# A change to a kernel

A Trainium2 kernel in Tile. Each change is traced through the code before it is run; then its result is given, and at the end why.

## The inputs

From the reference program:

~~~python
D_MODEL = 1024
BATCH = 1
SEQ = 512
DEPTH = 2
GRID_W = 64
CTX_LEN = 256
EPS = 1e-6
LN_EPS = 64e-5
MIX_W = D_MODEL
CHUNK = 128
A_GROUPS = 4
A_WIDTH = MIX_W // 2
A_GDIM = A_WIDTH // A_GROUPS
B_HEAD = 64
B_WIDTH = MIX_W // 2
B_HEADS = B_WIDTH // B_HEAD
DECAY_LORA = 64
AAA_LORA = 64
GATE_LORA = 128
C_WIDTH = MIX_W
C_HEADS = 4
C_HEAD = C_WIDTH // C_HEADS
QKV_BLOCK = 4
C_CHUNK = 128
D_FF = 2816
N_EVEN = (DEPTH + 1) // 2
N_ODD = DEPTH // 2
AB_IN = 2 * A_WIDTH + 3 * B_WIDTH + 2 * DECAY_LORA + 2 * AAA_LORA + GATE_LORA
C_IN = 2 * C_WIDTH + 4 * C_HEADS
kernel_name = 'hybrid_gmlp_rwkv7_mlstm_dit_block'
_first_inputs = setup_inputs
_narrow_inputs = setup_inputs
~~~

The reference program's inputs, by name, type and shape:

~~~text
x: float32 [1, 512, 1024]
c: float32 [1, 1024]
ctx: float32 [1, 256, 1024]
c_ctx: float32 [1024]
ada_w: float32 [2, 1024, 6144]
ada_b: float32 [2, 6144]
norm_mix_pre: float32 [2, 1024]
norm_mix_post: float32 [2, 1024]
norm_ffn_pre: float32 [2, 1024]
norm_ffn_post: float32 [2, 1024]
ffn_up: float32 [2, 1024, 5632]
ffn_conv: float32 [2, 3, 3, 2816]
ffn_conv_b: float32 [2, 2816]
ffn_down: float32 [2, 2816, 1024]
ab_w_in: float32 [1, 1024, 2944]
ab_w_out: float32 [1, 1024, 1024]
a_ws: float32 [1, 4, 128, 128]
a_bs: float32 [1, 4, 128]
a_gv: float32 [1, 4, 128]
b_shift: float32 [1, 3, 1536]
b_w0: float32 [1, 2, 512]
b_w_up: float32 [1, 2, 64, 512]
b_a0: float32 [1, 2, 512]
b_a_up: float32 [1, 2, 64, 512]
b_g_up: float32 [1, 128, 512]
b_kk: float32 [1, 512]
b_ka: float32 [1, 512]
b_rk: float32 [1, 8, 64]
b_ln_g: float32 [1, 8, 64]
b_ln_b: float32 [1, 8, 64]
c_w_in: float32 [1, 1024, 2064]
c_w_out: float32 [1, 1024, 1024]
c_conv: float32 [1, 3, 1024]
c_conv_b: float32 [1, 1024]
c_wq: float32 [1, 256, 4, 4]
c_wk: float32 [1, 256, 4, 4]
c_wv: float32 [1, 256, 4, 4]
c_bi: float32 [1, 2, 4]
c_bf: float32 [1, 2, 4]
c_norm: float32 [1, 4, 256]
c_skip: float32 [1, 1024]
~~~

## The kernel

This version passes the check below. Parts that the changes do not touch are left out, as marked.

~~~python
import math
from contextlib import ExitStack
import numpy as np
import concourse.bass as bass
import concourse.tile as tile
from concourse import mybir
F32 = mybir.dt.float32
F32R = mybir.dt.float32r
AF = mybir.ActivationFunctionType
ALU = mybir.AluOpType
PSUM = bass.MemoryType.PSUM
DRAM = bass.MemoryType.DRAM
P = 128
D = 1024
KT = 8
T = 768
TC = 256
TL = 512
EPS = 1e-6
LN_EPS = 64e-5
NH = 22
EH = math.exp(-0.5)
class _Cols:
    def __init__(self):
        self.n = 0
        self.at = {}
    def add(self, name, k):
        self.at[name] = (self.n, k)
        self.n += k
PC = _Cols()
# ... lines 31 to 43 left out
PF = _Cols()
# ... lines 45 to 47 left out
PM = _Cols()
# ... lines 49 to 53 left out
CC = _Cols()
# ... lines 55 to 57 left out
def build(tc, *args, **kw):
    with ExitStack() as ctx:
        _build(ctx, tc, *args, **kw)
def _build(ctx, tc, xall, par, cst, ada_w, w_in, w_out, ffn_up, ffn_down, lora, wsT, a_bs, c_in, c_gate, c_out, selc, mneg, parf, parm, out, dbg=None, upto=None):
    nc = tc.nc
    dbg = dbg or {}
    def dump(name, ap):
        if name in dbg:
            nc.sync.dma_start(dbg[name], ap)
    cp = ctx.enter_context(tc.tile_pool(name="const", bufs=1))
    dr = ctx.enter_context(tc.tile_pool(name="dram", bufs=1, space=DRAM))
    sm = ctx.enter_context(tc.tile_pool(name="small", bufs=1))
    class psm:
        pool, bufs, alias = None, {}, {}
    def bank(name, tag="pj"):
        tag = psm.alias.get(tag, tag)
        return psm.pool.tile([P, 512], F32, tag=tag, name=name, bufs=psm.bufs[tag])
    def psum_pool(stack, name, **bufs):
        psm.pool = stack.enter_context(tc.tile_pool(name=name, bufs=1, space=PSUM))
        psm.bufs = bufs
    par_s = cp.tile([P, PC.n], F32, name="par_s")
    nc.scalar.dma_start(par_s, par)
    cst_s = cp.tile([P, CC.n], F32, name="cst_s")
    nc.scalar.dma_start(cst_s, cst)
    def pc(name, i=0, n=1):
        o, k = PC.at[name]
        return par_s[:, o + i:o + i + n]
    def cc(name):
        o, k = CC.at[name]
        return cst_s[:, o:o + k]
    ident = cc("ident")
    eps_t = cp.tile([P, 4], F32, name="eps_t")
# ... lines 90 to 93 left out
        pool, raw, hi, lo = None, 2, 2, 2
    def load_raw(src, name):
        raw = strm.pool.tile([P, 1024], F32, tag="raw", name=f"raw_{name}", bufs=strm.raw)
        nc.sync.dma_start(raw, src)
        return raw
    def load_w(src, name):
        raw = load_raw(src, name)
        hi = strm.pool.tile([P, 1024], F32R, tag="hi", name=f"hi_{name}", bufs=strm.hi)
        lo = strm.pool.tile([P, 1024], F32R, tag="lo", name=f"lo_{name}", bufs=strm.lo)
        nc.scalar.activation(hi, raw, AF.Copy)
        nc.vector.tensor_tensor(lo, raw, hi.bitcast(F32), ALU.subtract)
        return hi, lo
    def split(h, hi, lo):
        nc.vector.tensor_copy(hi, h)
        nc.vector.tensor_tensor(lo, h, hi.bitcast(F32), ALU.subtract)
    mm = nc.tensor.matmul
    V = nc.vector
    A = nc.scalar
    G = nc.gpsimd
    silu = cp.tile([P, KT, 32], F32, name="silu")
# ... lines 114 to 116 left out
    mod = [cp.tile([P, 2, 48], F32, name=f"mod{l}") for l in range(2)]
    def ada_gen(l, g, pool, tag, rawb, cols=1024):
        pb = bank(f"ada_{l}_{g}", tag)
        for kt in range(KT):
            for c0 in range(0, 2048, cols):
                raw = pool.tile([P, cols], F32, tag="araw", name=f"ada{l}{g}{kt}{c0}", bufs=rawb)
                nc.sync.dma_start(raw, ada_w[l, g, kt, :, c0:c0 + cols])
                for q2 in range(cols // 512):
                    q = c0 // 512 + q2
                    nc.tensor.matmul(pb[32 * q:32 * q + 32, :], silu[:, kt, :],
                                     raw[:, q2 * 512:(q2 + 1) * 512],
                                     start=(kt == 0), stop=(kt == KT - 1))
            yield
        sb = pool.tile([P, 512], F32, tag="araw", name=f"adasb_{l}_{g}", bufs=rawb)
        nc.vector.tensor_copy(sb, pb)
# ... lines 132 to 140 left out
    def ada(*args):
        for _ in ada_gen(*args):
            pass
    gsc = {}
    def scale_vec(l, which):
        t = cp.tile([P, 2, 8], F32, name=f"gsc{l}{which}")
        nm = ("mix_pre", "ffn_pre")[which] + str(l)
        mi = (1, 4)[which]
        for cnd in range(2):
            nc.vector.scalar_tensor_tensor(t[:, cnd, :], mod[l][:, cnd, mi * 8:mi * 8 + 8], 1.0,
                                           pc(nm, 0, 8), ALU.add, ALU.mult)
        gsc[(l, which)] = t
    def rstd_from(ss, name, inv_n, np_=P):
        r = sm.tile([P, 1], F32, tag="rstd", name=f"rstd_{name}", bufs=6)
        nc.gpsimd.tensor_scalar(r, ss, inv_n, EPS, ALU.mult, ALU.add)
        nc.gpsimd.tensor_tensor(r, r, eps_t[:, 2:3], ALU.pow)
        return r
    def norm_T(l, which, xt, hh, hl, pool, groups=((0, 2, 1), (2, 4, 0)), tags=("t",), inplace=False):
# ... lines 159 to 161 left out
        for i in [t0 + k for t0, nt, _ in groups for k in range(nt)]:
            ss = sm.tile([P, 1], F32, tag="ss", name=f"ss_{l}{which}{i}", bufs=6)
            xi = pool.tile([P, D], F32, tag="xn", name=f"xn_{l}{which}{i}", bufs=2 if inplace else 6)
# ... lines 165 to 170 left out
        for (t0, nt, cnd) in groups:
            for kt in range(KT):
# ... lines 173 to 176 left out
                h = pool.tile([P, 512], F32, tag="hf", name=f"hf_{l}{which}{t0}{kt}", bufs=2)
# ... lines 178 to 195 left out
    def conv3(dst, src, w0, w1, w2, n, bias=None):
        if bias is None:
            nc.scalar.activation(dst, src, AF.Copy, scale=w1)
        else:
            nc.scalar.activation(dst, src, AF.Identity, scale=w1, bias=bias)
        nc.vector.scalar_tensor_tensor(dst[:, 1:n], src[:, 0:n - 1], w0, dst[:, 1:n], ALU.mult, ALU.add)
        nc.vector.scalar_tensor_tensor(dst[:, 0:n - 1], src[:, 1:n], w2, dst[:, 0:n - 1], ALU.mult, ALU.add)
    def dump_i(dst, src):
        nc.sync.dma_start(dst, src)
    mixd = dr.tile([8, P, T], F32, name="mixd")
    rkvd = dr.tile([9, P, T], F32, name="rkvd")
    def weave(*gens):
        live = [[g, 0, n] for g, n in gens]
        while live:
            k = min(range(len(live)), key=lambda j: (live[j][1] + 0.5) / live[j][2])
            try:
                next(live[k][0])
                live[k][1] += 1
            except StopIteration:
                live.pop(k)
    def run(gen):
        for _ in gen:
            pass
    with ExitStack() as lx:
        keep = lx.enter_context(tc.tile_pool(name="keep0", bufs=1))
        sgd = keep.tile([P, T], F32, name="sgd")
        lwg = keep.tile([P, 512], F32, name="lwg")
        nc.scalar.dma_start(lwg, lora[:, 1024:1536])
        rx = ExitStack()
        hp = rx.enter_context(tc.tile_pool(name="hT0", bufs=1, side="right"))
        hh = hp.tile([P, KT, T], F32R, name="hh0")
        hl = hp.tile([P, KT, T], F32R, name="hl0")
        wkR = rx.enter_context(tc.tile_pool(name="strm0", bufs=1, side="right"))
        strm.pool, strm.raw = wkR, 3
        psum_pool(lx, "ps0", pj=2, X=2, Y=2, W=2)
        with ExitStack() as nx:
            npool = nx.enter_context(tc.tile_pool(name="nrm0", bufs=1))
            xt = []
            for i in range(6):
                xi = npool.tile([P, D], F32, tag="xt", name=f"x0_{i}", bufs=6)
# ... lines 236 to 240 left out
        wkS = lx.enter_context(tc.tile_pool(name="set3", bufs=1))
        wkP = rx.enter_context(tc.tile_pool(name="prep0", bufs=1, side="right"))
        lw = wkP.tile([P, 1024], F32, name="lw")
        nc.scalar.dma_start(lw, lora[:, 0:1024])
        wsT_s = wkR.tile([P, 512], F32, name="wsT_s")
        nc.scalar.dma_start(wsT_s, wsT)
        scm = wkP.tile([P, T], F32, name="scm")
        G.memset(scm, 1.0)
        G.memset(scm.rearrange("p (c t) -> p c t", t=64)[:, :, 0:1], 0.0)
        hw0 = wkP.tile([P, 16], F32, name="hw0")
        V.tensor_scalar(hw0[:, 0:8], pc("w0", 0, 8), 0.5, None, ALU.mult)
        V.tensor_scalar(hw0[:, 8:16], pc("a0", 0, 8), 0.5, None, ALU.mult)
        hka = wkP.tile([P, 8], F32, name="hka")
# ... lines 254 to 256 left out
        ones = wkR.tile([1, P], F32, name="ones")
# ... lines 258 to 260 left out
        twd = wkP.tile([P, T], F32, name="twd")
        adt = wkP.tile([P, T], F32, name="adt")
        prt = [0]
        def prbank(name):
            prt[0] += 1
            return bank(name, "XY"[prt[0] % 2])
        def unit(col, name):
            return proj_cm(load_w(w_in[col], f"win{col}"), hh, hl, name)
        def lora_in(i, dst, fn, sc):
            pl, pcx = unit(20 + i, f"lora{i}")
            A.activation(dst[:, 0:TC], pcx, fn, scale=sc)
            A.activation(dst[:, TC:T], pl, fn, scale=sc)
        def conv_tile(col, pool, tag, name, bufs=1):
            pl, pcx = unit(col, name)
            y = pool.tile([P, T], F32, tag=tag, name=name, bufs=bufs)
            ci = col - 8
            for (a, n, src) in ((0, TC, pcx), (TC, TL, pl)):
                conv3(y[:, a:a + n], src, pc("shift0", ci), pc("shift1", ci), pc("shift2", ci), n)
            return y
        def bcast_mm(lhsT, rhs, name, bk):
            pb = bk(f"{name}b")
            mm(pb[:, :TC], lhsT, rhs[:, 0:TC], start=True, stop=True)
            pa = bk(f"{name}a")
            mm(pa, lhsT, rhs[:, TC:T], start=True, stop=True)
            return ((slice(0, TC), pb[:, :TC]), (slice(TC, T), pa))
        def rev(ap, d):
            return ap[:, ::-1] if d else ap
        st = {}
        setd = [dr.tile([P, 9216], F32, name=f"setd{ct}") for ct in range(3)]
        SET = (("RB", 3072), ("LB", 3072), ("TT", 1536), ("vT", T), ("bv", T))
        def set_tiles(pool, ct):
            return {k: pool.tile([P, n], F32, tag=k, name=f"{k}{ct}", bufs=1) for k, n in SET}
        def set_part(ct, k):
            o = 0
            for kk_, n in SET:
                if kk_ == k:
                    return setd[ct][:, o:o + n]
                o += n
        c3 = lambda t: t.rearrange("p (c t) -> p c t", t=64)
        def prep_e(ct, kT, rT):
            s = st[ct]
            W = lambda tag, name: wkP.tile([P, T], F32, tag=tag, name=f"{name}{ct}", bufs=TMP if tag == "tmp" else 1)
# ... lines 303 to 312 left out
            A.activation(kkh, kk, AF.Copy, scale=-0.5)
            yield
            kds = s["bv"]
            RBv = s["RB"].rearrange("p (u a t) -> p u a t", a=2, t=64)
            LBv = s["LB"].rearrange("p (u a t) -> p u a t", a=2, t=64)
            for d in range(2):
                n = f"{ct}_{d}"
                r0 = 64 * d
                def up(wofs, src, nm):
                    w = lw[r0:r0 + 64, wofs + ct * 128:wofs + ct * 128 + 128]
                    pb = prbank(f"{nm}b{n}")
                    mm(pb[:, :TC], w, src[r0:r0 + 64, 0:TC], start=True, stop=True)
                    pa = prbank(f"{nm}a{n}")
                    mm(pa, w, src[r0:r0 + 64, TC:T], start=True, stop=True)
                    return pa, pb[:, :TC]
                sl_l, sl_c = (slice(TC, T), slice(0, TC)) if d == 0 else (slice(0, TL), slice(TL, T))
                zl, zc = up(0, twd, "zw")
                sg = W("tmp", f"sg{d}_")
                hb = hw0[:, d * 4 + ct:d * 4 + ct + 1]
                A.activation(sg[:, sl_c], rev(zc, d), AF.Tanh, scale=0.5, bias=hb)
                A.activation(sg[:, sl_l], rev(zl, d), AF.Tanh, scale=0.5, bias=hb)
                al, ac = up(512, adt, "za")
                a = W("tmp", f"a{d}_")
                hb = hw0[:, 8 + d * 4 + ct:8 + d * 4 + ct + 1]
                A.activation(a[:, sl_c], rev(ac, d), AF.Tanh, scale=0.5, bias=hb)
                A.activation(a[:, sl_l], rev(al, d), AF.Tanh, scale=0.5, bias=hb)
                A.activation(sg, sg, AF.Identity, bias=1.0)
                cs = W("tmp", f"cs{d}_")
                V.tensor_tensor_scan(cs, scm, sg, 0.0, ALU.mult, ALU.add)
                Pe = wkP.tile([P, 12, 65], F32, tag="Pe", name=f"Pe{n}", bufs=2)
                G.memset(Pe[:, :, 0:1], 1.0)
                A.activation(Pe[:, :, 1:65], c3(cs), AF.Exp, scale=-0.5 * EH)
                Pi = W("tmp", f"Pi{d}_")
                A.activation(Pi, cs, AF.Exp, scale=0.5 * EH)
                G.tensor_copy(s["PL"][:, d * 12:d * 12 + 12], Pe[:, :, 64])
                yield
                rb, lb = RBv[:, d * 12:d * 12 + 12], LBv[:, d * 12:d * 12 + 12]
                V.tensor_tensor(rb[:, :, 0, :], c3(rev(kk, d)), Pe[:, :, 0:64], ALU.mult)
                bt = W("tmp", f"bt{d}_")
                V.scalar_tensor_tensor(bt, a, 1.0, rev(kkh, d), ALU.add, ALU.mult)
                A.activation(a, a, AF.Identity, scale=hka[:, ct:ct + 1], bias=hka[:, 4 + ct:5 + ct])
                V.tensor_tensor(lb[0:64, :, 0, :], c3(bt)[0:64], c3(Pi)[0:64], ALU.mult)
                G.tensor_tensor(lb[64:128, :, 1, :], c3(bt)[64:128], c3(Pi)[64:128], ALU.mult)
                yield
                V.tensor_tensor(rb[:, :, 1, :], c3(rev(rT, d)), Pe[:, :, 1:65], ALU.mult)
                V.tensor_tensor(a, a, rev(kT, d), ALU.mult)
                V.tensor_tensor(lb[0:64, :, 1, :], c3(a)[0:64], c3(Pi)[0:64], ALU.mult)
                G.tensor_tensor(lb[64:128, :, 0, :], c3(a)[64:128], c3(Pi)[64:128], ALU.mult)
                if d == 0:
                    A.copy(kds, a)
                else:
                    G.tensor_tensor(kds, kds, rev(a, 1), ALU.add)
                yield
            V.scalar_tensor_tensor(kds, rT, pc("rk", ct), kds, ALU.mult, ALU.mult)
            for sl, pb in bcast_mm(B64, kds, f"bon{ct}", prbank):
                V.tensor_tensor(kds[:, sl], pb, s["vT"][:, sl], ALU.mult)
            if ct < 3:
                for k in ("vT", "bv"):
                    nc.sync.dma_start(set_part(ct, k), s[k])
            yield
        def prep_n(ct):
            s = st[ct]
            RBv = s["RB"].rearrange("p (u a t) -> p u a t", a=2, t=64)
            LBv = s["LB"].rearrange("p (u a t) -> p u a t", a=2, t=64)
            NF = wkP.tile([P, 2, 32, 32], F32, tag="NF", name=f"NF{ct}")
            G.memset(NF[:, 0, 24:32, :], 0.0)
            for g8 in range(3):
                px, py = bank(f"nx{ct}{g8}", "X"), bank(f"ny{ct}{g8}", "Y")
                for k in range(8):
                    u = g8 * 8 + k
                    mm(px[0:64, k * 64:k * 64 + 64], LBv[0:64, u, 0, :], RBv[0:64, u, 0, :], start=True, stop=True)
                    mm(py[64:128, k * 64:k * 64 + 64], LBv[64:128, u, 1, :], RBv[64:128, u, 0, :], start=True, stop=True)
                us = slice(g8 * 8, g8 * 8 + 8)
                for (pp, b0, e) in ((px, 0, A), (py, 64, V)):
                    p3 = pp.rearrange("p (u t) -> p u t", t=64)
                    cpy = e.copy if e is A else e.tensor_copy
                    cpy(NF[b0:b0 + 32, :, us, :].rearrange("p a u t -> p u a t"),
                        p3[b0:b0 + 32].rearrange("p u (a t) -> p u a t", a=2))
                    cpy(NF[b0 + 32:b0 + 64, 0, us], p3[b0 + 32:b0 + 64, :, 32:64])
                    cpy(NF[b0 + 32:b0 + 64, 1, us], p3[b0:b0 + 32, :, 32:64])
                yield
            if ct < 3:
                for k in ("RB", "LB"):
                    nc.sync.dma_start(set_part(ct, k), s[k])
            s["NF"] = NF
        def prep_t(ct):
            s = st[ct]
            NF = s["NF"]
            Ai = wkP.tile([P, 32, 32], F32, tag="Ai", name=f"Ai{ct}")
            V.transpose(Ai, NF[:, 0].rearrange("p u t -> p t u"))
            On = wkP.tile([P, 24, 32], F32, tag="On", name=f"On{ct}")
            V.transpose(On, NF[:, 1, 0:24])
            Ti = wkP.tile([P, 32, 32], F32, tag="Ti", name=f"Ti{ct}")
            G.memset(Ti, 0.0)
            G.memset(Ti.rearrange("p a b -> p (a b)")[:, 0:1024:33], 1.0)
            for s_ in range(31):
                m = 31 - s_
                tp = wkP.tile([P, 272], F32, tag="fs", name=f"fs{ct}{s_}")
                tpv = tp[:, :m * (s_ + 1)].rearrange("p (a b) -> p a b", b=s_ + 1)
                V.tensor_tensor(tpv, Ai[:, s_ + 1:32, s_:s_ + 1].to_broadcast([P, m, s_ + 1]),
                                Ti[:, s_:s_ + 1, 0:s_ + 1].to_broadcast([P, m, s_ + 1]), ALU.mult)
                V.tensor_tensor(Ti[:, s_ + 1:32, 0:s_ + 1], Ti[:, s_ + 1:32, 0:s_ + 1], tpv, ALU.add)
                if s_ % 3 == 2:
                    yield
            TW = wkP.tile([P, 2, 32, 32], F32, tag="NF", name=f"TW{ct}")
            Td, Tn = TW[:, 0], TW[:, 1]
            V.transpose(Td, Ti)
            V.transpose(Tn, Ti.rearrange("p t s -> p s t"))
            TT = c3(s["TT"])
            tdu = Td.rearrange("p t u -> p u t")
            for b0 in (0, 64):
                G.memset(TT[b0 + 32:b0 + 64, :, 0:32], 0.0)
                A.copy(TT[b0:b0 + 32, :, 0:32], tdu[b0:b0 + 32, 0:24, :])
                A.copy(TT[b0 + 32:b0 + 64, :, 32:64], tdu[b0 + 32:b0 + 64, 0:24, :])
            yield
            Wm = wkP.tile([P, 24, 32], F32, tag="Ai", name=f"Wm{ct}")
            for (u0, nu) in ((0, 16), (16, 8)):
                for b0 in (0, 64):
                    pw = prbank(f"w{ct}{u0}{b0}")
                    for k in range(nu):
                        mm(pw[b0:b0 + 32, k * 32:k * 32 + 32], On[b0 + 32:b0 + 64, u0 + k, :],
                           TT[b0 + 32:b0 + 64, u0 + k, 32:64], start=True, stop=True)
                    A.copy(Wm[b0:b0 + 32, u0:u0 + nu, :], pw[b0:b0 + 32, 0:nu * 32].rearrange("p (u t) -> p u t", t=32))
                yield
            for (u0, nu) in ((0, 16), (16, 8)):
                for b0 in (0, 64):
                    pw = prbank(f"t{ct}{u0}{b0}")
                    for k in range(nu):
                        mm(pw[b0:b0 + 32, k * 32:k * 32 + 32], Tn[b0:b0 + 32, :, u0 + k],
                           Wm[b0:b0 + 32, u0 + k, :], start=True, stop=True)
                    V.tensor_copy(TT[b0:b0 + 32, u0:u0 + nu, 32:64],
                                  pw[b0:b0 + 32, 0:nu * 32].rearrange("p (u t) -> p u t", t=32))
                yield
            if ct < 3:
                nc.sync.dma_start(set_part(ct, "TT"), s["TT"])
        def chain(ct, lane, B):
            s = st[ct]
            RBv = s["RB"].rearrange("p (u a t) -> p u a t", a=2, t=64)
            LBv = s["LB"].rearrange("p (u a t) -> p u a t", a=2, t=64)
            PL, TT, vT, bv = s["PL"], c3(s["TT"]), s["vT"], s["bv"]
            L = f"{lane}"
            ctag = "XY"[lane]
            y = B.tile([P, T], F32, tag="yy" + L, name=f"y{ct}")
            hsl = (slice(0, 64), slice(64, 128))
            us_ = lambda i: (i, 12 + (8 + i) % 12)
            nat = lambda i: slice(704 - 64 * ((8 + i) % 12), 768 - 64 * ((8 + i) % 12))
            def both(v, i, sl):
                u0, u1 = us_(i)
                return v[sl, u0:u1 + 1:u1 - u0]
            def astage(i):
                n = f"{ct}_{i}"
                us = us_(i)
                Z = B.tile([P, 2, 2, 2, 64], F32, tag="Z" + L, name=f"Z{n}", bufs=2)
                vr = B.tile([P, 64], F32, tag="vr" + L, name=f"vr{n}")
                G.tensor_copy(vr, rev(vT[:, nat(i)], 1))
                ap = (bank(f"ax{n}", "pj"), bank(f"ay{n}", "pj"))
                chunk = lambda v, d: v[:, us[d]].rearrange("p a t -> p (a t)")
                for d in range(2):
                    for h in range(2):
                        mm(ap[h][:, d * 128:d * 128 + 128], chunk(LBv, d)[hsl[h]], chunk(RBv, d)[hsl[h]], start=True, stop=True)
                for d in range(2):
                    nc.tensor.transpose(ap[0][:, 256 + d * 128:384 + d * 128], chunk(LBv, d), ident)
                    nc.tensor.transpose(ap[1][0:64, 256 + d * 128:384 + d * 128], vr if d else vT[:, i * 64:i * 64 + 64], ident)
                Am = B.tile([P, 2, 2, 128], F32, tag="Am" + L, name=f"Am{n}", bufs=2)
                Lt = B.tile([P, 2, 128], F32, tag="Lt" + L, name=f"Lt{n}", bufs=2)
                for h in range(2):
                    V.tensor_tensor(Am[:, h], ap[h][:, 0:256].rearrange("p (d t) -> p d t", d=2),
                                    maskA.unsqueeze(1).to_broadcast([P, 2, 128]), ALU.mult)
                    G.tensor_copy(Am[hsl[h], h, :, 0:64], both(RBv, i, hsl[h])[:, :, 0, :])
                A.copy(Lt, ap[0][:, 256:512].rearrange("p (d t) -> p d t", d=2))
                vps = ap[1][0:64, 256:512].rearrange("p (d c) -> p d c", d=2)
                for h in range(2):
                    A.copy(Z[hsl[1 - h], :, :, h], vps[:, :, hsl[h]].unsqueeze(1).to_broadcast([64, 2, 2, 64]))
                return Z, Am, Lt
            Z, Am, Lt = astage(0)
            for h in range(2):
                G.memset(Z[hsl[h], 0, :, h], 0.0)
            yield
            for i in range(12):
                us = us_(i)
                n = f"{ct}_{i}"
                cx, cy = bank(f"cx{n}", ctag), bank(f"cy{n}", ctag)
                cb = (cx, cy)
                for d in range(2):
                    for h in range(2):
                        mm(cx[hsl[h], d * 64:d * 64 + 64], Am[:, h, d, 0:64], Z[:, 0, d, h], start=True, stop=True)
                Q = B.tile([P, 2, 64], F32, tag="Q" + L, name=f"Q{n}", bufs=2)
                V.tensor_copy(Q, cx[:, 0:128].rearrange("p (d t) -> p d t", d=2))
                yield
                for d in range(2):
                    for h in range(2):
                        mm(cb[h][hsl[h], 128 + d * 64:192 + d * 64], TT[hsl[h], us[d], :], Q[hsl[h], d, :], start=True, stop=True)
                for h in range(2):
                    (A.copy if h else V.tensor_copy)(Z[hsl[h], 1, :, h], cb[h][hsl[h], 128:256].rearrange("p (d t) -> p d t", d=2))
                yield
                if i < 11:
                    for d in range(2):
                        for h in range(2):
                            mm(cx[hsl[h], 256 + d * 64:320 + d * 64], Lt[:, d, hsl[h]], Z[:, 1, d, h], start=True, stop=True)
                    if i:
                        S0 = B.tile([P, 2, 64], F32, tag="S0" + L, name=f"S0{n}")
                        for d in range(2):
                            for h in range(2):
                                A.activation(S0[hsl[h], d], Z[hsl[h], 0, d, h], AF.Copy, scale=PL[hsl[h], us[d]:us[d] + 1])
                    Zn, Amn, Ltn = astage(i + 1)
                    for d in range(2):
                        for h in range(2):
                            pl_ = PL[hsl[h], us[d]:us[d] + 1]
                            sp = cx[hsl[h], 256 + d * 64:320 + d * 64]
                            if i:
                                V.scalar_tensor_tensor(Zn[hsl[h], 0, d, h], sp, pl_, S0[hsl[h], d], ALU.mult, ALU.add)
                            else:
                                V.tensor_scalar(Zn[hsl[h], 0, d, h], sp, pl_, None, ALU.mult)
                yield
                for d in range(2):
                    if i:
                        for h in range(2):
                            mm(cb[h][hsl[h], 384 + d * 64:448 + d * 64], Z[hsl[h], 0, d, h], RBv[hsl[h], us[d], 1, :], start=True, stop=False)
                    for h in range(2):
                        mm(cb[h][hsl[h], 384 + d * 64:448 + d * 64], Z[:, 1, d, h], Am[:, h, d, 64:128], start=not i, stop=True)
                for d in range(2):
                    for h in range(2):
                        o = cb[h][hsl[h], 384 + d * 64:448 + d * 64]
                        yo = y[hsl[h], nat(i)][:, ::-1] if d else y[hsl[h], i * 64:i * 64 + 64]
                        if i in (0, 1, 4, 5, 6, 7):
                            (A.copy if h else V.tensor_copy)(yo, o)
                        else:
                            V.tensor_tensor(yo, yo, o, ALU.add)
                if i < 11:
                    Z, Am, Lt = Zn, Amn, Ltn
                yield
            cbank = lambda name: bank(name, ctag)
            E = lambda name: B.tile([P, T], F32, tag="ep", name=f"{name}{ct}", bufs=3)
            yc = E("yc")
            sq = E("sqy")
            for sl, pb in bcast_mm(cc("Cen"), y, f"cen{ct}", cbank):
                V.tensor_copy(yc[:, sl], pb)
                A.activation(sq[:, sl], pb, AF.Square)
            rs = E("rs")
            for sl, pb in bcast_mm(B64, sq, f"var{ct}", cbank):
                A.activation(rs[:, sl], pb, AF.Ln, scale=1.0 / 64, bias=lnb)
            A.activation(rs, rs, AF.Exp, scale=-0.5)
            V.scalar_tensor_tensor(yc, yc, pc("ln_g", ct), rs, ALU.mult, ALU.mult)
            V.scalar_tensor_tensor(yc, yc, pc("ln_b", ct), bv, ALU.add, ALU.add)
            for sl, pb in bcast_mm(lwg[:, ct * 128:ct * 128 + 128], sgd, f"g{ct}", cbank):
                V.tensor_tensor(yc[:, sl], pb, yc[:, sl], ALU.mult)
            nc.sync.dma_start(mixd[4 + ct], yc)
        def sgu(g):
            pl, pcx = unit(g, f"u{g}")
            ug = wkR.tile([P, T], F32, tag="ug", name=f"ug{g}", bufs=1)
            A.activation(ug[:, 0:TC], pcx, AF.Gelu_apprx_tanh)
            A.activation(ug[:, TC:T], pl, AF.Gelu_apprx_tanh)
            yield
            pl, pcx = unit(4 + g, f"vg{g}")
            vg = wkR.tile([P, T], F32, tag="vg", name=f"vg{g}", bufs=1)
            A.activation(vg[:, 0:TC], pcx, AF.Gelu_apprx_tanh)
            A.activation(vg[:, TC:T], pl, AF.Gelu_apprx_tanh)
            ab = wkR.tile([1, P], F32, tag="abs", name=f"abs{g}", bufs=2)
            nc.sync.dma_start(ab, a_bs[:, g * 128:g * 128 + 128])
            yield
            pbs = bank(f"pbs{g}", "W")
            mm(pbs[:, :P], ones, ab, start=True, stop=True)
            bsb = wkR.tile([P, P], F32, tag="bsb", name=f"bsb{g}")
            V.tensor_copy(bsb, pbs[:, :P])
            for (t0, nt) in ((0, 2), (2, 4)):
                pt = bank(f"vt{g}{t0}", "W")
                for i in range(nt):
                    tk = t0 + i
                    nc.tensor.transpose(pt[:, i * 128:i * 128 + 128], vg[:, tk * 128:tk * 128 + 128], ident)
                vns = []
                for i in range(nt):
                    tk = t0 + i
                    ss = sm.tile([P, 1], F32, tag="ss", name=f"sgss{g}{tk}", bufs=6)
                    vn = wkR.tile([P, P], F32, tag="vn", name=f"vn{g}{tk}", bufs=5)
                    A.activation(vn, pt[:, i * 128:i * 128 + 128], AF.Square, accum_out=ss)
                    r = rstd_from(ss, f"sg{g}{tk}", 1.0 / 128)
                    V.tensor_scalar(vn, pt[:, i * 128:i * 128 + 128], r, None, ALU.mult)
                    vns.append(vn)
                pz = bank(f"pz{g}{t0}", "W")
                for i in range(nt):
                    mm(pz[:, i * 128:i * 128 + 128], vns[i], wsT_s[:, g * 128:g * 128 + 128], start=True, stop=True)
                w = nt * 128
                o = vg[:, t0 * 128:t0 * 128 + w]
                ugs = ug[:, t0 * 128:t0 * 128 + w]
                V.scalar_tensor_tensor(o.rearrange("p (a q) -> p a q", q=128),
                                       pz[:, 0:w].rearrange("p (a q) -> p a q", q=128), pc("a_gv", g),
                                       bsb.unsqueeze(1).to_broadcast([P, nt, 128]),
                                       ALU.mult, ALU.add)
                V.tensor_tensor(ugs, o, ugs, ALU.mult)
                yield
            nc.sync.dma_start(mixd[g], ug)
        def ada_job(jobs, pool, rawb):
            for (l, g) in jobs:
                yield from ada_gen(l, g, pool, "W", rawb)
        def krv(ct):
            out = []
            for c0, tag in ((12, "kT"), (8, "rT"), (16, "vT")):
                out.append(conv_tile(c0 + ct, wkS if tag == "vT" else wkP, tag, f"{tag}{ct}"))
                yield
            st[ct] = {"vT": out[2], "k": out[0], "r": out[1]}
        def chained(*gens):
            for g in gens:
                yield from g
        def start_prep(ct):
            PLt = keep.tile([P, 24], F32, name=f"PL{ct}")
            st[ct]["PL"] = PLt
            for k, n in SET:
                if k != "vT":
                    st[ct][k] = wkS.tile([P, n], F32, tag=k, name=f"{k}{ct}")
            return prep_e(ct, st[ct]["k"], st[ct]["r"])
        TMP = 5
        for i, (dst, fn, sc) in enumerate(((twd, AF.Tanh, 1.0), (adt, AF.Copy, 1.0), (sgd, AF.Tanh, 0.5))):
            lora_in(i, dst, fn, sc)
        V.tensor_scalar(sgd, sgd, 0.5, 0.5, ALU.mult, ALU.add)
        run(krv(0))
        for ct in range(4):
            weave((chained(start_prep(ct), prep_n(ct)), 11), *([(sgu(ct), 4)] if ct < 3 else []))
            weave((prep_t(ct), 15), (krv(ct + 1), 3) if ct < 3 else (sgu(3), 4))
        rx.close()
        cx1 = ExitStack()
        sb = {2: lx.enter_context(tc.tile_pool(name="set2", bufs=1))}
        B = lx.enter_context(tc.tile_pool(name="chain0", bufs=1))
        sb[1] = sb[0] = lx.enter_context(tc.tile_pool(name="set1", bufs=1))
        order = ("RB", "LB", "vT", "TT", "bv")
        def load_set(ct, pool, sfx):
            for k in order:
                n = dict(SET)[k]
                t = pool.tile([P, n], F32, tag=k + sfx, name=f"{k}r{ct}")
                nc.sync.dma_start(t, set_part(ct, k))
                st[ct][k] = t
        load_set(2, sb[2], "")
        load_set(1, sb[1], "")
        weave((chain(3, 0, B), 50), (chain(2, 1, B), 50), (ada_job([(0, 1), (0, 2)], B, 2), 16))
        load_set(0, wkS, "") if False else load_set(0, sb[0], "b")
        weave((chain(1, 0, B), 50), (chain(0, 1, B), 50), (ada_job([(1, 0), (1, 1), (1, 2)], B, 2), 24))
        if upto == "mix":
            return
    def gate_bcast(l, which, cnd, pool, name, tag):
        gcol = (2, 5)[which]
        nm = ("mix_post", "ffn_post")[which] + str(l)
        gg = sm.tile([P, 8], F32, tag="gg", name=f"gg_{name}", bufs=2)
        V.tensor_tensor(gg, mod[l][:, cnd, gcol * 8:gcol * 8 + 8], pc(nm, 0, 8), ALU.mult)
        gb = pool.tile([P, D], F32, tag="gb", name=f"gb_{name}", bufs=2)
        for hf in range(2):
            pb = bank(f"gbp_{name}{hf}", tag)
            for k in range(4):
                dg = pool.tile([P, P], F32, tag="dg", name=f"dg_{name}{hf}{k}", bufs=2)
                V.tensor_scalar(dg, ident, gg[:, hf * 4 + k:hf * 4 + k + 1], None, ALU.mult)
                mm(pb[:, k * 128:k * 128 + 128], cc("ones"), dg, start=True, stop=True)
            A.copy(gb[:, hf * 512:hf * 512 + 512], pb)
        return gb
    def post(srcs, sqs, gb, xin, xout, pool, name):
        ss = sm.tile([P, 1], F32, tag="ss", name=f"pss_{name}", bufs=6)
        G.tensor_tensor(ss, sqs[0], sqs[1], ALU.add)
        r = rstd_from(ss, f"p_{name}", 1.0 / D)
        for hf in range(2):
            sl = slice(hf * 512, hf * 512 + 512)
            t = pool.tile([P, 512], F32, tag="pt", name=f"pt_{name}{hf}", bufs=2)
            V.scalar_tensor_tensor(t, srcs[hf], r, gb[:, sl], ALU.mult, ALU.mult)
            V.tensor_tensor(xout[:, sl], t, xin[:, sl], ALU.add)
    def sumsq(src, pool, name):
        q = sm.tile([P, 1], F32, tag="sq", name=f"sq_{name}", bufs=12)
        j = pool.tile([P, 512], F32, tag="junk", name=f"jk_{name}", bufs=2)
        A.activation(j, src, AF.Square, accum_out=q)
        return q
    def out_proj(l, w_dram, ah, al, toks, xin, xout, pool):
        gb = {c: gate_bcast(l, 0, c, pool, f"o{l}{c}", "o") for c in sorted({t[1] for t in toks}, reverse=True)}
        W = [[load_w(w_dram[hf, k], f"wo{l}{hf}{k}") for k in range(4)] for hf in range(2)]
        for (ti, cnd, col) in toks:
            o = [bank(f"o{l}{ti}{hf}", "o") for hf in range(2)]
            for kt in range(KT):
                for hf in range(2):
                    wh = W[hf][kt // 2][0][:, (kt % 2) * 512:(kt % 2) * 512 + 512]
                    wl = W[hf][kt // 2][1][:, (kt % 2) * 512:(kt % 2) * 512 + 512]
                    lh, ll = ah[:, kt, col:col + 128], al[:, kt, col:col + 128]
                    mm(o[hf], lh, wh, start=(kt == 0), stop=False)
                    mm(o[hf], lh, wl, start=False, stop=False)
                    mm(o[hf], ll, wh, start=False, stop=(kt == KT - 1))
            sq = [sumsq(o[hf], pool, f"o{l}{ti}{hf}") for hf in range(2)]
            post(o, sq, gb[cnd], xin(ti), xout[ti], pool, f"o{l}{ti}")
    def ffn(l, xt, ctx_too, final=None):
        hx = ExitStack()
        with ExitStack() as fx:
            hp = hx.enter_context(tc.tile_pool(name=f"fh{l}", bufs=1, side="right"))
            hh = hp.tile([P, KT, T], F32R, name=f"fhh{l}")
            hl = hp.tile([P, KT, T], F32R, name=f"fhl{l}")
            with ExitStack() as nx:
                npool = nx.enter_context(tc.tile_pool(name=f"fn{l}", bufs=1))
                psum_pool(nx, f"fnp{l}", t=4)
                norm_T(l, 1, xt, hh, hl, npool, ((0, 2, 1), (2, 4, 0)) if ctx_too else ((2, 4, 0),))
            with tc.tile_pool(name=f"fhid{l}", bufs=1) as hidp:
                hid = hidp.tile([P, NH, T if ctx_too else TL], F32, name=f"hid{l}")
                fpar = hidp.tile([P, PF.n], F32, name=f"fpar{l}")
                nc.scalar.dma_start(fpar, parf[l])
                lo_ = TC if ctx_too else 0
                with ExitStack() as sx:
                    sp = sx.enter_context(tc.tile_pool(name=f"fs{l}", bufs=1))
                    strm.pool, strm.raw, strm.hi, strm.lo = sp, 3, 3, 3
                    psum_pool(sx, f"fp{l}", pj=8)
                    for j in range(NH):
                        ua = load_w(ffn_up[l, j], f"fa{l}{j}")
                        pa, pac = proj_cm(ua, hh, hl, f"fa{l}{j}", ctx_too)
                        ub = load_w(ffn_up[l, NH + j], f"fb{l}{j}")
                        pb, pbc = proj_cm(ub, hh, hl, f"fb{l}{j}", ctx_too)
                        fw = lambda t: fpar[:, PF.at[f"fc{t}"][0] + j:PF.at[f"fc{t}"][0] + j + 1]
                        fb = fpar[:, PF.at["fcb"][0] + j:PF.at["fcb"][0] + j + 1]
                        cv = sp.tile([P, TL], F32, tag="cv", name=f"cv{l}{j}", bufs=2)
                        A.activation(cv, pa, AF.Identity, scale=fw(4), bias=fb)
                        src = pa.rearrange("p (r c) -> p r c", c=64)
                        dst = cv.rearrange("p (r c) -> p r c", c=64)
                        for ky in range(3):
                            for kx in range(3):
                                if ky == 1 and kx == 1:
                                    continue
                                dy, dx = ky - 1, kx - 1
                                r0, r1 = max(0, -dy), 8 - max(0, dy)
                                c0, c1 = max(0, -dx), 64 - max(0, dx)
                                dv = dst[:, r0:r1, c0:c1]
                                V.scalar_tensor_tensor(dv, src[:, r0 + dy:r1 + dy, c0 + dx:c1 + dx], fw(ky * 3 + kx), dv,
                                                       ALU.mult, ALU.add)
                        A.activation(cv, cv, AF.Gelu_apprx_tanh)
                        V.tensor_tensor(hid[:, j, lo_:lo_ + TL], cv, pb, ALU.mult)
                        if ctx_too:
                            cvc = sp.tile([P, TC], F32, tag="cvc", name=f"cvc{l}{j}", bufs=2)
                            conv3(cvc, pac, fw(3), fw(4), fw(5), TC, bias=fb)
                            A.activation(cvc, cvc, AF.Gelu_apprx_tanh)
                            V.tensor_tensor(hid[:, j, 0:TC], cvc, pbc, ALU.mult)
                hx.close()
                with ExitStack() as sx:
                    sp = sx.enter_context(tc.tile_pool(name=f"fd{l}", bufs=1))
# ... lines 743 to 746 left out
                    y0 = sp.tile([P, nt, 512], F32, name=f"y0_{l}")
                    sq = {}
                    gb = {}
                    for hf in range(2):
                        o = [bank(f"fo{l}{hf}{i}", "o") for i in range(nt)]
                        for k2 in range(11):
                            wh, wl = load_w(ffn_down[l, hf, k2], f"fd{l}{hf}{k2}")
                            for k in range(2):
                                kt = k2 * 2 + k
                                hi = sp.tile([P, T], F32R, tag="hhi", name=f"hhi{l}{hf}{kt}", bufs=3)
                                lo = sp.tile([P, T], F32R, tag="hlo", name=f"hlo{l}{hf}{kt}", bufs=3)
# ... lines 758 to 772 left out
                        else:
                            for i in range(nt):
                                cnd = 1 if (ctx_too and i < 2) else 0
                                ti = i if ctx_too else i + 2
                                post([y0[:, i], o[i]], [sq[(0, i)], sq[(1, i)]], gb[cnd], xt[ti], xt[ti], sp, f"f{l}{i}")
                                if final is not None:
                                    nc.sync.dma_start(final[(ti - 2) * 128:(ti - 1) * 128, :], xt[ti])
    xp = ctx.enter_context(tc.tile_pool(name="x", bufs=1))
    xcx = ctx.enter_context(ExitStack())
    xcp = xcx.enter_context(tc.tile_pool(name="xc", bufs=1))
    xt = [(xcp if i < 2 else xp).tile([P, D], F32, name=f"x{i}") for i in range(6)]
    with ExitStack() as ox:
        op = ox.enter_context(tc.tile_pool(name="op0", bufs=1))
        psum_pool(ox, "opp0", o=8)
        strm.pool, strm.raw, strm.hi, strm.lo = op, 2, 8, 8
        ah = op.tile([P, KT, T], F32R, name="ah0")
        al = op.tile([P, KT, T], F32R, name="al0")
        for k in range(KT):
            m = op.tile([P, T], F32, tag="mixl", name=f"mixl{k}", bufs=2)
            nc.scalar.dma_start(m, mixd[k])
            split(m, ah[:, k], al[:, k])
        def xin(i):
            t = op.tile([P, D], F32, tag="xin", name=f"xin{i}", bufs=2)
            nc.scalar.dma_start(t, xall[i])
            return t
# ... lines 798 to 812 left out
    with ExitStack() as ox:
        with ExitStack() as lx:
            hp = lx.enter_context(tc.tile_pool(name="hT1", bufs=1, side="right"))
            hh = hp.tile([P, KT, T], F32R, name="hh1")
            hl = hp.tile([P, KT, T], F32R, name="hl1")
            with ExitStack() as nx:
                npool = nx.enter_context(tc.tile_pool(name="nrm1", bufs=1))
# ... lines 820 to 822 left out
            op = ox.enter_context(tc.tile_pool(name="act1", bufs=1))
            ah = op.tile([P, KT, TL], F32R, name="ah1")
            al = op.tile([P, KT, TL], F32R, name="al1")
            pk = lx.enter_context(tc.tile_pool(name="pers1", bufs=1))
            psum_pool(lx, "ps1", pj=3, q=2, c=3)
            mpar = pk.tile([P, PM.n], F32, name="mpar")
            nc.scalar.dma_start(mpar, parm)
            def pm(name, i=0, n=1):
                o = PM.at[name][0]
                return mpar[:, o + i:o + i + n]
            R = 64
            csb = pk.tile([P, 8, 6], F32, name="csb")
            colt = pk.tile([P, 18, R], F32, name="colt")
            nmb_rows = pk.tile([R, TL], F32, name="nmb_rows")
            sel = pk.tile([R, 8, P], F32, name="sel")
            gx = ExitStack()
            rw = gx.enter_context(tc.tile_pool(name="rows", bufs=1))
            strm.pool, strm.raw, strm.hi, strm.lo = rw, 1, 1, 1
            rn = rw.tile([R, 4, T], F32, name="rn")
            u = load_w(c_gate, "cgate")
            pl, pcx = proj_cm(u, hh, hl, "gates")
            RT = lambda name: rw.tile([R, T], F32, name=name)
# ... lines 845 to 864 left out
            ms = rw.tile([R, 7], F32, name="ms")
# ... lines 866 to 871 left out
            def nat(dst, fn):
                for d in range(2):
                    q = slice(32 * d, 32 * d + 32)
                    for (a, b) in ((0, TC), (TC, T)):
                        o = dst(q, a, b)
                        if o is not None:
                            fn(o[:, ::-1] if d else o, q, slice(a, b))
            ms3 = ms[:, 0:6].unsqueeze(2).to_broadcast([R, 6, 128])
# ... lines 880 to 889 left out
            cs = rw.tile([R, 6], F32, name="cs")
# ... lines 891 to 912 left out
            wk = lx.enter_context(tc.tile_pool(name="wk1", bufs=1))
            strm.pool, strm.raw, strm.hi, strm.lo = wk, 2, 2, 2
            cnh = wk.tile([P, 8], F32, name="cnh")
            V.tensor_scalar(cnh, pm("c_norm", 0, 8), 0.5, None, ALU.mult)
            skq = wk.tile([P, 8], F32, name="skq")
            V.tensor_scalar(skq, pm("c_skip", 0, 8), 0.25, None, ALU.mult)
            msk = wk.tile([P, 2, P], F32, name="msk")
            nc.scalar.dma_start(msk.rearrange("p d t -> p (d t)"), mneg)
            qmask = cc("qmask")
            def head(h):
                qT = wk.tile([P, 2, TL], F32, tag="qT", name=f"qT{h}")
                kT = wk.tile([P, 2, TL], F32, tag="kT", name=f"kTc{h}")
                kt_ = wk.tile([P, 6, 256], F32, tag="ktok", name=f"ktok{h}")
                vt = wk.tile([P, 6, 257], F32, tag="vtok", name=f"vtok{h}")
                G.memset(vt[:, :, 256:257], 1.0)
                xcs, zs = [], []
                for k2 in range(2):
# ... lines 930 to 932 left out
                    xm = wk.tile([P, T], F32, tag="xm", name=f"xm{ct}")
                    cv = wk.tile([P, T], F32, tag="cv1", name=f"cv1{ct}")
# ... lines 935 to 937 left out
                    xc = wk.tile([P, T], F32, tag="xc", name=f"xc{ct}", bufs=2)
# ... lines 939 to 942 left out
                    for w in range(3):
                        b = wk.tile([P, 32, 4], F32, tag="bd", name=f"bd{ct}{w}", bufs=3)
# ... lines 945 to 960 left out
                for k2 in range(2):
# ... lines 962 to 964 left out
                    z = wk.tile([P, TL], F32, tag="z", name=f"z{ct}", bufs=2)
                    A.activation(z, pl, AF.Tanh, scale=0.5)
                    zs.append(z)
                nmt = wk.tile([P, 2, TL], F32, tag="nmt", name=f"nmt{h}")
# ... lines 969 to 972 left out
                St = wk.tile([P, 4, P], F32, tag="St", name=f"St{h}")
# ... lines 974 to 979 left out
                hs = [wk.tile([P, 256], F32, tag="hsum", name=f"hs{h}{n}", bufs=4) for n in range(4)]
                seen = set()
                C = [None, None]
                for i in range(6):
                    for d in range(2):
                        n = i if d == 0 else (1 - i if i < 2 else 7 - i)
                        nm = f"{h}{i}{d}"
                        if n >= 2:
                            m = n - 2
                            Dm = wk.tile([P, P], F32, tag="Dm", name=f"Dm{nm}", bufs=2)
# ... lines 990 to 996 left out
                            it = wk.tile([P, 257], F32, tag="it", name=f"it{nm}", bufs=2)
# ... lines 998 to 1001 left out
                            dn = sm.tile([P, 1], F32, tag="dn", name=f"dn{nm}", bufs=4)
                            V.scalar_tensor_tensor(dn, it[:, 256:257], -1.0, it[:, 256:257], ALU.mult, ALU.max)
                            V.tensor_scalar(dn, dn, col(2, n, d, h), None, ALU.max)
                            V.reciprocal(dn, dn)
                            if n not in seen:
                                V.tensor_scalar(hs[m], it[:, 0:256], dn, None, ALU.mult)
                                seen.add(n)
                            else:
                                V.scalar_tensor_tensor(hs[m], it[:, 0:256], dn, hs[m], ALU.mult, ALU.add)
                        if i < 5:
                            vw = wk.tile([P, 257], F32, tag="vw", name=f"vw{nm}", bufs=2)
                            A.activation(vw, vt[:, n], AF.Copy, scale=col(3, n, d, h))
                            Cn = wk.tile([P, 2, 257], F32, tag=f"C{d}", name=f"C{nm}", bufs=2)
# ... lines 1015 to 1023 left out
                for m in range(4):
                    q = sm.tile([P, 1], F32, tag="ss", name=f"hq{h}{m}", bufs=6)
                    it = wk.tile([P, 257], F32, tag="it", name=f"hj{h}{m}", bufs=2)
# ... lines 1027 to 1044 left out
        op2 = ox.enter_context(tc.tile_pool(name="op1", bufs=1))
        strm.pool, strm.raw, strm.hi, strm.lo = op2, 2, 8, 8
# ... lines 1047 to 1057 left out
    def put(name, v, cols=PC, dst=par):
        o, k = cols.at[name]
        dst[:, o:o + k] = np.ascontiguousarray(v.reshape(k, P).T)
# ... lines 1061 to 1091 left out
    def putc(name, v):
        o, k = CC.at[name]
        cst[:, o:o + k] = v
# ... lines 1095 to 1131 left out
def kernel(**inputs):
    import concourse.bacc as bacc
    from concourse.bass_utils import run_bass_kernel_spmd
    packed = host_pack(inputs)
    nc = bacc.Bacc("TRN2", target_bir_lowering=False, num_devices=1)
    arrays, args = {}, []
    for name, a in packed.items():
        a = np.ascontiguousarray(a)
        arrays[f"in_{name}_dram"] = a
        args.append(nc.dram_tensor(f"in_{name}_dram", a.shape, mybir.dt.from_np(a.dtype), kind="ExternalInput").ap())
    out = nc.dram_tensor("out_0_dram", (TL, D), F32, kind="ExternalOutput").ap()
# ... lines 1143 to 1147 left out
~~~

## The check

Each version is built for the chip and then run in the instruction-level simulator with its race detector on. The run must end, and the outputs must be finite and agree with the reference within bounds. A version can fail by a data race, a semaphore race, a deadlock, NaN or inf, wrong values, a read of memory that it has not written, or a refusal by the build. The simulator fills memory that was never written with NaN and refuses most reads of bytes that still belong to an earlier tile. Tile gives a tile its slot at its first write; tiles of one tag take their slots in the order in which the code first writes them, while other ready work may be reordered; a deadlock over slots is found when the kernel is built. The race detector takes semaphore waits and drains, with what follows from them, as order. Queue order serves between TensorE's matmuls and transposes, except in the row-tile case below; on another engine it does not order a compute instruction's write after an earlier compute instruction's read, whatever the distance. It also counts as data races, when nothing orders them, two engines on one PSUM bank and 32-partition quadrant, reads included; two matmuls from different row tiles of one tiling mode into one bank and quadrant; and two Pool instructions in which different Q7 cores both read or both write the same 16 partitions, the cores being counted from each operand's start partition. A wait on an engine's compute instruction covers its earlier compute instructions. Most reads of SBUF or PSUM bytes last written under another tensor's name are refused, padding included.

## Change 1, to the kernel above

~~~diff
--- before.py
+++ after.py
@@ -418,6 +418,7 @@
             Td, Tn = TW[:, 0], TW[:, 1]
             V.transpose(Td, Ti)
             V.transpose(Tn, Ti.rearrange("p t s -> p s t"))
+            s["TT"] = wkS.tile([P, 1536], F32, tag="TT", name=f"TT{ct}")
             TT = c3(s["TT"])
             tdu = Td.rearrange("p t u -> p u t")
             for b0 in (0, 64):
@@ -617,7 +618,7 @@
             PLt = keep.tile([P, 24], F32, name=f"PL{ct}")
             st[ct]["PL"] = PLt
             for k, n in SET:
-                if k != "vT":
+                if k not in ("vT", "TT"):
                     st[ct][k] = wkS.tile([P, n], F32, tag=k, name=f"{k}{ct}")
             return prep_e(ct, st[ct]["k"], st[ct]["r"])
         TMP = 5
@@ -625,9 +626,15 @@
             lora_in(i, dst, fn, sc)
         V.tensor_scalar(sgd, sgd, 0.5, 0.5, ALU.mult, ALU.add)
         run(krv(0))
-        for ct in range(4):
-            weave((chained(start_prep(ct), prep_n(ct)), 11), *([(sgu(ct), 4)] if ct < 3 else []))
-            weave((prep_t(ct), 15), (krv(ct + 1), 3) if ct < 3 else (sgu(3), 4))
+        def front(ct):
+            yield from krv(ct)
+            yield from start_prep(ct)
+            yield from prep_n(ct)
+        weave((chained(start_prep(0), prep_n(0)), 11), (sgu(0), 4))
+        weave((prep_t(0), 15), (front(1), 14), (sgu(1), 4))
+        weave((prep_t(1), 15), (front(2), 14), (sgu(2), 4))
+        weave((prep_t(2), 15), (front(3), 14))
+        weave((prep_t(3), 15), (sgu(3), 4))
         rx.close()
         cx1 = ExitStack()
         sb = {2: lx.enter_context(tc.tile_pool(name="set2", bufs=1))}
~~~

### Trace

1. The diff, hunk by hunk.
 - Hunk 1: `prep_t` makes `s["TT"]` itself, pool `wkS`, tag `TT`, [P, 1536], just before `TT = c3(s["TT"])`.
 - Hunk 2: `start_prep` no longer makes `TT`. RB, LB and bv are still made there.
 - Hunk 3: a generator `front(ct)` chains `krv`, `start_prep` and `prep_n`. The loop becomes five weaves, in which `prep_t(ct)` runs beside `front(ct + 1)`. Tags touched by the overlap, among others: kT, rT, vT, RB, LB, bv, tmp, Pe, NF, and the PSUM tags pj, X, Y, W.

2. Hunk 1: who writes TT, and under what name, before its first read? `G.memset(TT[b0 + 32:b0 + 64, :, 0:32], 0.0)` and the two `A.copy` calls write columns 0:32 of the lower half, and both column halves of the rest except the strip 32:64 of rows b0 to b0+31. That strip is written by `V.tensor_copy(TT[b0:b0 + 32, u0:u0 + nu, 32:64], ...)` for u 0..15 and 16..23. The matmuls for Wm read `TT[b0 + 32:b0 + 64, ..., 32:64]`, which the second `A.copy` has written. The DMA to `set_part(ct, "TT")` comes last, and `chain(3, ...)` reads `st[3]["TT"]`, the same tile. The tile is complete before any read.

3. Does anything read `st[ct]["TT"]` before `prep_t`? `prep_e` shows uses of bv, RB, LB, vT and PL (part of it is left out), and `prep_n` stores only RB and LB. TT1 follows TT0's store, since `prep_t(1)` stands in a later weave than `prep_t(0)`. The TT slot turns over in order.

4. Hunk 3: is `st[ct]` filled in time? `yield from start_prep(ct)` is evaluated only after `krv(ct)` has run to its end, which sets `st[ct]`. `start_prep` then sets PL and the tiles and returns `prep_e`. In `prep_n`, `s["NF"] = NF` runs after its last yield; weave exhausts all generators before returning, so `prep_t(1)` finds it. No missing key.

5. The single-slot tags of `front(1)`: kT1 and rT1 follow the reads of kT0 and rT0 in `prep_e(0)`, all in the first weave. vT0 and bv0 are stored at the end of `prep_e(0)`, and RB0 and LB0 at the end of `prep_n(0)`. `prep_t(0)` reads none of them. Those releases depend only on earlier code.

6. What tags do `prep_t(0)` and `front(1)` both use? Ai, On, Ti and fs belong to `prep_t` alone. Shared are `NF` (`TW = wkP.tile([P, 2, 32, 32], F32, tag="NF", ...)` and `NF = wkP.tile(..., tag="NF", ...)`, pool default one slot) and the banks X and Y, two slots each (`psum_pool(lx, "ps0", pj=2, X=2, Y=2, W=2)`).

7. The yields. `prep_t`: s_ = 2, 5, ..., 29 gives 10, one after TT, two in the Wm loop, two in the last loop: 15. Counted from 0, segment 10 holds s_ = 30, TW and TT; 11 and 12 compute Wm for u0 = 0 and 16; 13 and 14 read `Tn[b0:b0 + 32, :, u0 + k]`; 15 is the store.
 `front`: `krv` 3 (0..2), `prep_e` first part 3, d = 0 4..6, d = 1 7..9, bonus 10, then `prep_n` g8 = 0, 1, 2 at 11, 12, 13. That is 14 yields.

8. The weave by hand, key (c + 0.5)/n. First trips: prep_t 0.033, front 0.036, prep_t 0.100, front 0.107, sgu 0.125. Middle: prep_t 7 at 0.500, front 7 at 0.536. Last trips:
 - prep_t 10 at 0.700: TW0 first written.
 - front 10 at 0.750: bonus banks.
 - prep_t 11 at 0.767: Wm, u0 = 0.
 - front 11 at 0.821: NF1 memset, px and py of g8 = 0.
 - prep_t 12 at 0.833: Wm, u0 = 16.
 - front 12 at 0.893: g8 = 1.
 - prep_t 13 at 0.900: Tn read, u0 = 0.
 - front 13 at 0.964: g8 = 2.
 - prep_t 14 at 0.967: Tn read, u0 = 16.
 The sgu segments (0.125, 0.375, 0.625, 0.875) use tag W for their own banks, with its projections in the left-out `proj_cm`.

9. Can NF1 get the single NF slot at front 11? TW0 holds it and is released only after its last reader, the Tn matmuls of prep_t 14, which stand later in the code. That alone is not yet a cycle: independent ready work may be scheduled ahead, and the Tn matmuls need only Wm, Tn and a bank. The question passes to the banks.

10. Which X and Y banks are asked for after front 10? `prbank` alternates, so each pair b0 = 0, 64 takes one X and one Y. Per tag, the code order from front 11 on is:
 - front 11: px (or py) of g8 = 0.
 - prep_t 12: a pw for Wm.
 - front 12: px (or py) of g8 = 1.
 - prep_t 13: a pw for Tn.
 - front 13, then prep_t 14.
 The px and py of g8 = 0 can be written by matmul, since LB1 and RB1 are ready. They are drained only by the `cpy` calls in `prep_n`, that is, into NF1. They keep their slot while NF1 has none. The Wm pw uses the second slot and is drained into Wm0, which needs no NF1. Then g8 = 1 takes that second slot and likewise can only drain into NF1. The next tile of the tag, the pw of prep_t 13, has no slot left.

11. Can the pw of prep_t 13 slip ahead of g8 = 1? Tiles of one tag are first written in the order of the code, and g8 = 1 is earlier. The circle is: pw of prep_t 13 needs a bank held by px or py of g8 = 0 or 1; those need their copies into NF1; NF1 needs the slot of TW0; TW0 needs the Tn matmuls into that pw. It holds in X and in Y, with no engine timing involved. In the old order `prep_n(1)` stood in a weave after `prep_t(0)` had ended, so TW0's release never waited on it.

12. Other places, briefly. Weaves 3 and 4 repeat the 15 to 14 interleaving with the same circle. The tmp, Pe and pj slots drain by code that does not touch NF. Growth in SBUF is none: the same tags and sizes are used. The body of `prep_e` is partly left out and that of `proj_cm` wholly, but the circle rests on printed lines, provided the unseen lines of `prep_e` hold no yield.

13. Weighing. The TT move holds. The NF and X/Y circle is met first, already in the second weave, and is certain on every schedule that keeps the tag order; since a cycle over slots is detected while building, no data result should be reached. The forecast is a deadlock.

Verdict before the run: it deadlocks (chance of passing: 4 in 100).

### Result

The version deadlocked.

~~~text
DeadlockException: Deadlock detected!
Tile TT1_2405 (needed by I-2406, InstMemset from kernel.py::425) is waiting for a slot of tag 'TT' of pool 'set3' (bufs=1); all of that tag's slots are held by TT0_1633.
Tile NF1_1686 (needed by I-1687, InstMemset from kernel.py::378) is waiting for a slot of tag 'NF' of pool 'prep0' (bufs=1); all of that tag's slots are held by TW0_1630.
Tile Ti2_2656 (needed by I-2657, InstMemset from kernel.py::406) is waiting for a slot of tag 'Ti' of pool 'prep0' (bufs=1); all of that tag's slots are held by Ti1_1884.
Tile Pe3_0_2929 (needed by I-2930, InstMemset from kernel.py::343) is waiting for a slot of tag 'Pe' of pool 'prep0' (bufs=2); all of that tag's slots are held by Pe2_0_2216, Pe2_1_2338.
Tile t000_1796 (needed by I-1797, InstMatmult from kernel.py::442) is waiting for a slot of tag 'Y' of pool 'ps0' (bufs=2); all of that tag's slots are held by ny10_1689, ny11_1773.
Tile t0064_1814 (needed by I-1815, InstMatmult from kernel.py::442) is waiting for a slot of tag 'X' of pool 'ps0' (bufs=2); all of that tag's slots are held by nx10_1688, nx11_1772.
Tile kT3_2724 (needed by I-2725, InstActivation from kernel.py::198) is waiting for a slot of tag 'kT' of pool 'prep0' (bufs=1); all of that tag's slots are held by kT2_1952.
Tile pc_rT3_2746 (needed by I-2747, InstMatmult from kernel.py::192) is waiting for a slot of tag 'pj' of pool 'ps0' (bufs=2); all of that tag's slots are held by pc_kT3_2674, pl_kT3_2699.
Tile hi_win3_3260 (needed by I-3262, InstActivation from kernel.py::103) is waiting for a slot of tag 'hi' of pool 'strm0' (bufs=2); all of that tag's slots are held by hi_win11_2742, hi_win19_2814.
If the tiles on a line above must be live at the same time, raise bufs= for their tag or give some of them another tag.
  line 1150, in kernel: with tile.TileContext(nc) as tc:
~~~

## Trying a fix

Step 11 found this fault. In the message `t000` and `t0064` wait for Y and X held by `ny10`, `ny11` and `nx10`, `nx11`; their copies need `NF1`, which waits for `TW0`. `TW0` must be read out before `prep_n(1)` takes banks.

~~~diff
--- before.py
+++ after.py
@@ -632,7 +632,7 @@
             yield from prep_n(ct)
         weave((chained(start_prep(0), prep_n(0)), 11), (sgu(0), 4))
-        weave((prep_t(0), 15), (front(1), 14), (sgu(1), 4))
-        weave((prep_t(1), 15), (front(2), 14), (sgu(2), 4))
-        weave((prep_t(2), 15), (front(3), 14))
+        weave((prep_t(0), 15), (front(1), 11), (sgu(1), 4))
+        weave((prep_t(1), 15), (front(2), 11), (sgu(2), 4))
+        weave((prep_t(2), 15), (front(3), 11))
         weave((prep_t(3), 15), (sgu(3), 4))
         rx.close()
~~~

With 11, front segment 11 has key 11.5/11 = 1.045, after prep_t 14 at 0.967 and 15 at 1.033. All Tn reads then precede NF1, px and py, in all three weaves. Front segments 0 to 10 still overlap `prep_t`, and SBUF does not grow. Bonus banks at 0.955 drain into bv, without NF. The remaining risk is a race in the new overlap, such as Pool work on partial partitions, or a left-out line. Chance of passing: 86 in 100.

The patched version passed the check.

The run confirms that the build's circle is gone with the three weights together; none was tested alone, and the patched version was not run on a chip. It cures the fault for the check. "must be read out before" is too strong: by the code, though untried, a second NF slot would also break the circle, given SBUF space, and so would letting only the banks of g8 = 0 come before the last Tn reads, since the other slot of X and of Y stays free for them. The patch gives up interleaving `prep_n` with `prep_t`. The segment numbers rest on unseen `prep_e` lines holding no yield.

## Why change 1 failed

The rule that decides the case is Tile's, as the check section prints it: tiles of one tag are first written in the order of the code, so a later bank of X or Y cannot pass an earlier one, however ready its matmul is. The slot counts, one for NF and two each for X and Y, are in the code. In the passing kernel `prep_n(ct + 1)` stood in a weave after `prep_t(ct)` had ended, so every read of `Tn` came before the next NF and its banks.

On a chip. The build stops while the instructions are being ordered, so no program exists and nothing reaches a chip.

The trace in hindsight. Steps 8 to 11 decided it, and they hold: the order of the segments, the X and Y slots filled, and no later bank of a tag ahead of an earlier one. Recounted, the 15 and 14 yields and the keys hold. The last sentence of step 2 overstates: the Wm matmuls read the 32:64 columns of rows b0 + 32 to b0 + 63 before the strip 32:64 of rows b0 to b0 + 31 is written, so the tile is not complete before any read, though the bytes read have been written. The result settles the doubt in step 9 whether the Tn matmuls could be ordered ahead. Step 12's claim that weaves 3 and 4 repeat the circle was not tested alone: the failing build stopped with the first circle unbroken, and the patched version changes all three weights at once. The count of 14 takes it that the unseen lines of `prep_e` hold no yield; the printed weight 11 for `prep_e` and `prep_n` agrees.

To carry over. When two generators that share a tag are interleaved, and one can wait for a slot that the other holds, check whether the holder's last reads need another tag, in PSUM or SBUF, whose slots the waiter fills earlier in code order and can drain only into the tile it waits for.
